# A change to a kernel

A Trainium2 kernel in raw Bass. Each change is traced through the code before it is run; then its result is given, and at the end why.

## The inputs

From the reference program:

~~~python
D_MODEL = 1024
BATCH = 1
SEQ = 512
DEPTH = 1
ROPE_THETA = 10000.0
NORM_EPS = 1e-6
Q_BLOCK = 128
DIFF_HEADS = 4
DIFF_HEAD_DIM = 64
DIFF_V_DIM = 2 * DIFF_HEAD_DIM
DIFF_WIDTH = DIFF_HEADS * DIFF_V_DIM
DIFF_QK_COLS = DIFF_HEADS * 2 * DIFF_HEAD_DIM
MLA_HEADS = 4
MLA_NOPE = 128
MLA_ROPE = 64
MLA_V = 128
MLA_Q_RANK = 384
MLA_KV_RANK = 256
MLA_WIDTH = MLA_HEADS * MLA_V
SPLIT_SIZES = (DIFF_QK_COLS, DIFF_QK_COLS, DIFF_WIDTH, DIFF_WIDTH,
               MLA_Q_RANK, MLA_KV_RANK, MLA_ROPE, MLA_WIDTH,
               D_MODEL, D_MODEL)
IN_COLS = sum(SPLIT_SIZES)
GRID_W = 64
CTX_LEN = 256
N_MIXERS = 2
N_HY_LAYERS = (DEPTH + N_MIXERS - 1) // N_MIXERS
N_ML_LAYERS = DEPTH // N_MIXERS
EPS = 1e-6
SHORT_W = 3
HY_EMB_BANDS = 16
HY_EMB_DIM = 1 + 2 * HY_EMB_BANDS
HY_FILTER_WIDTH = 64
HY_MAX_DECAY = math.log(1e-2) / 0.3
HY_MIN_DECAY = math.log(1e-2) / 1.5
ML_INNER = 2 * D_MODEL
ML_HEADS = 4
ML_HEAD_DIM = ML_INNER // ML_HEADS
ML_QKV_BLOCK = 4
def setup_inputs(seed=0):
    out = dict(first_inputs(seed))
    for name, value in second_inputs(seed + 1).items():
        if name != "x":
            out[name + "_2"] = value
    return out
def setup_inputs(seed=0):
    import zlib
    import numpy as np
    out = dict(_drawn_inputs(seed))
    spreads = {}
    factors = {'diff_lambda_q1': 8.0,
     'diff_lambda_k1': 5.835,
     'diff_lambda_q2': 200.0,
     'diff_lambda_k2': 2.683,
     'diff_subln': 4.235,
     'mla_q_norm': 8.0,
     'mla_kv_norm': 8.0,
     'mod_b_2': 3.383,
     'norm_g_2': 8.0,
     'final_g_2': 19.799,
     'hy_b_in_2': 8.0,
     'hy_sc_b_2': 8.0,
     'hy_f_b1_2': 8.0,
     'hy_f_b2_2': 7.698,
     'hy_f_b3_2': 7.082,
     'hy_freq_2': 8.0,
     'hy_b_out_2': 200.0,
     'ffn_conv_b_2': 59.027}
    for name, (base, spread) in spreads.items():
        noise = np.random.default_rng([zlib.crc32(name.encode()), seed]).standard_normal(out[name].shape)
        drawn = base * np.exp(spread * noise) if base else spread * noise
        out[name] = jnp.asarray(drawn.astype(out[name].dtype))
    for name, factor in factors.items():
        out[name] = (out[name] * factor).astype(out[name].dtype)
    return out
~~~

## The kernel

This version passes the check below. Parts that the changes do not touch are left out, as marked.

~~~python
from contextlib import ExitStack
import math
import numpy as np
import concourse.bass as bass
from concourse import mybir
F32 = mybir.dt.float32
BF16 = mybir.dt.bfloat16
F32R = mybir.dt.float32r
I32 = mybir.dt.int32
ALU = mybir.AluOpType
ACT = mybir.ActivationFunctionType
AX = mybir.AxisListType
P = 128
SEQ, D = 512, 1024
TT = SEQ // P
KD = D // P
# ... lines 17 to 20 left out
Q_RANK, KV_RANK = 384, 256
KQ, KKV = Q_RANK // P, KV_RANK // P
# ... lines 23 to 27 left out
ROWS, COLS = SEQ // 64, 64
TAPS = sorted(((r, c) for r in (-1, 0, 1) for c in (-1, 0, 1)), key=lambda t: t != (0, 0))
BANDS = 16
EMB = 1 + 2 * BANDS
FW = 64
RES = 4
NF = SEQ // RES
CH = 256
K_SPEC = (0, 1, 2, 3)
Z_SPEC = (4, 5, 6, 7)
P_BLOCK = (4, 3, 6, 1)
Q_BLOCK = (5, 0, 7, 2)
SLOT = 4096
LINE = 128
RING = 3
MASKED = 1e30
MOD_POOL_COLS = 128
MOD_POOL = 4 * D // MOD_POOL_COLS
MOD_DVE_COLS = 256
# ... lines 47 to 53 stand in the diff
UQ_W, UKV_W = 768, 1024
MOD_DVE = 2 * D // MOD_DVE_COLS
GATE_SUMS = 9
TWO_PI = 2.0 * math.pi
PI_1 = 6.28125
PI_2 = float(np.float32(np.round((TWO_PI - PI_1) * 2 ** 20) / 2 ** 20))
PI_3 = float(np.float32(TWO_PI - PI_1 - PI_2))
ROUNDER = 1.5 * 2.0 ** 23
PI_BELOW = float(np.nextafter(np.float32(math.pi), np.float32(0)))
SMALL = {}
_at = 0
for _name, _n in (("norm_in", KD), ("ident", P), ("norm_g1", KD), ("norm_g2", KD), ("q_norm", KQ), ("kv_norm", KKV),
                  ("hy_b_in", 24), ("hy_sc_w", 72), ("hy_sc_b", 24), ("conv_w", 9 * KF), ("conv_b", KF),
                  ("cond", KD), ("mod_b", 4 * KD), ("minus_t", TT), ("f_b", 3), ("freq", 1), ("subln", 1)):
# ... lines 68 to 72 left out
for _name, _n in (("pos_emb", SEQ), ("f_w1", FW), ("f_w2", FW), ("f_w3", 2 * FW)):
# ... lines 74 to 93 left out
NET_AFTER = (2, 4, 7)
# ... lines 95 to 97 left out
def build_program(nc, x_d, xT_d, pos_d, stream_d, mod_d, mod_b_d, small_d, early_d, rowed_d, masks_d,
# ... lines 99 to 101 left out
    def sem(name):
        if name not in sems:
            sems[name] = ctx.enter_context(nc.semaphore(name))
        return sems[name]
    with ctx:
# ... lines 107 to 119 left out
        def part(ap):
            pitch, n = ap.ap[0]
            first, column = divmod(ap.offset, pitch)
            a, b, twin = next(x for x in twins[ap.tensor.name] if x[0] <= column < x[1])
            return bass.AP(twin, first * (b - a) + column - a, [[b - a, n]] + [list(x) for x in ap.ap[1:]])
        x_sb = sb_twice("x_sb", [P, TT, D])
        hT = sb_twice("hT", [P, KD, SEQ])
# ... lines 127 to 136 left out
        modc = sb("modc", [P, 4 * KD])
        arena = sb_twice("arena", [P, 111 * 256], [(256 * a, 256 * b) for a, b in ((0, 44), (54, 70), (70, 111))])
        bank = [ctx.enter_context(nc.psum_tensor(f"bank{i}", [P, 512], F32))[:, :] for i in range(8)]
# ... lines 140 to 157 left out
        cqT = at(91, KQ * SEQ, KQ)
        ckv_low = at(89, 4096, KKV)[:, :, 0:SEQ]
        ckvT = at(71, KKV * SEQ, KKV)
# ... lines 161 to 169 left out
        rs_row = at(48, SEQ)
# ... lines 171 to 179 left out
        sgd = at(91, KD * SEQ, KD)
        sgm = at(32, KD * SEQ, KD)
# ... lines 182 to 190 left out
        norm_half = [at(79, 512)[0:1, :], row[0:1, SEQ:D]]
        decay = [at(62 + 2 * i, 512) for i in range(2)]
        def abs_tap(i, d):
            if i == 6:
                return row[:, SEQ:D] if d else at(85, 512)
# ... lines 196 to 198 left out
        h3T = row[:, 0:SEQ]
        rope_tmp = row[:, SEQ:D]
# ... lines 201 to 208 left out
        x0c = at(0, KD * SEQ, KD)
# ... lines 210 to 215 left out
        def y_high(k):
            return zT[:, k, 512:1024] if k < 4 else hT[:, k, :]
# ... lines 218 to 223 left out
        hid = at(0, KF * SEQ, KF)
        conv = [at(50 + 2 * i, 512) for i in range(2)]
        x_low = x_sb[:].rearrange("p a (b c) -> p (a b) c", c=SEQ)
        hT_low = at(54, KD * SEQ, KD)
        out_tok = [at(54 + 4 * i, D) for i in range(TT)]
        x4_squares = at(44, 512)
        hid_highs = at(70, 20 * SEQ, 20)
        def hid_high(k):
            return at(70 + 2 * k, 512) if k < 20 else hT[:, k - 20, :]
# ... lines 233 to 245 left out
        FIRST_UQ = len(pieces)
        pieces += [(C_UQ, j, "latq_done", 8) for j in range(KQ)]
# ... lines 248 to 307 left out
        def low_at(tag, k):
            return {"n1": 0, "n2": KD, "n3": 2 * KD}[tag] + k + 1
        NORM_BANK = (2, 1)
        LAST_BANK = 7
        N2_BANKS = (1, 2)
# ... lines 313 to 330 left out
        cq_low = chunk(C_UQ)[:, KQ * UQ_W:KQ * UQ_W + KQ * SEQ].rearrange("p (k t) -> p k t", k=KQ)
# ... lines 332 to 341 left out
        def _(sp):
            def load_chunk(c):
# ... lines 344 to 347 left out
                n = {C_UQ: KQ * UQ_W, C_UKV: KKV * UKV_W}.get(c, SLOT)
                sp.dma_start(chunk(c)[:, 0:n], stream_d[c][:, 0:n]).then_inc(sem(f"chunk_landed{slot_of(c)}"), 16)
            sp.dma_start(x_low[:, 0:2, :], xT_d[:, 0:2 * SEQ].rearrange("p (k t) -> p k t", k=2)).then_inc(sem("first_x_in"), 16)
            sp.dma_start(piece_parts(0)[0], stream_d[C_DQ][:, 0:PIECE]).then_inc(sem("first_weights_in"), 16)
            for p in range(1, PIECES):
                sp.dma_start(x_low[:, 2 * p:2 * p + 2, :],
                             xT_d[:, 2 * p * SEQ:(2 * p + 2) * SEQ].rearrange("p (k t) -> p k t", k=2)).then_inc(sem(f"first_landed{p}"), 16)
# ... lines 355 to 383 left out
        def _(pe):
            held = {}
            def take(b, name, count):
                if b in held and held[b] != (name, count):
                    pe.wait_ge(sem(held[b][0]), held[b][1])
                held[b] = (name, count)
            def product(out, pairs):
                for n, (l, r) in enumerate(pairs):
                    ins = nc.tensor.matmul(out, l, r, start=n == 0, stop=n == len(pairs) - 1)
                return ins
            def product3(out, lefts, rights, start=True, stop=True, terms=((0, 0), (0, 1), (1, 0))):
                passes = [(part(l[i]), part(r[j])) for i, j in terms
                          for l, r in zip(lefts, rights)]
                for n, (l, r) in enumerate(passes):
                    ins = nc.tensor.matmul(out, l, r, start=start and n == 0, stop=stop and n == len(passes) - 1)
                return ins
            def turn(b, blocks, first=0):
                for n, x in enumerate(blocks, first):
                    ins = nc.tensor.transpose(bank[b][0:x.shape[1], n * P:(n + 1) * P], x, ident)
                return ins
            def first_tiles(p, low_input, b0, name, tag, readers, turned, between=None, tile_end=None):
                turned(0)
# ... lines 406 to 411 stand in the diff
                            pe.wait_ge(sem("piece_high"), p + i + 1)
                        if k == 0:
                            take(b0 + i, *readers(i))
                        product3(bank[b0 + i], [(high[:, k, :],)], [(hT[:, k, :],)], start=k == 0, stop=False, terms=((0, 0),))
                    if k + 2 < KD:
                        turned(k + 2)
                if between:
                    between()
                for i in range(PIECES):
                    low, high = piece_parts(p + i)
                    pe.wait_ge(sem("piece_low"), p + i + 1)
                    for k in range(KD):
                        if i == 0:
                            pe.wait_ge(sem("input_split"), low_at(tag, k))
                        ins = product3(bank[b0 + i], [(high[:, k, :], low[:, k, :])], [(hT[:, k, :], low_input[:, k, :])],
                                       start=False, stop=k == KD - 1, terms=((0, 1), (1, 0)))
# ... lines 428 to 430 left out
            def split_tile(p, low_input, b, name, out, count):
                pe.wait_ge(sem("piece_low"), p + 1)
                take(b, out, count)
                low, high = piece_parts(p)
                product3(bank[b], [(high[:, k, :], low[:, k, :]) for k in range(KD)],
                         [(hT[:, k, :], low_input[:, k, :]) for k in range(KD)]).then_inc(sem(name), 1)
            def tok(k, m):
                return hT[:, k, m * P:(m + 1) * P]
# ... lines 439 to 445 left out
            def first_chunk():
                for q in range(PIECES):
                    low, high = piece_parts(q)
                    for i in range(2):
# ... lines 450 to 455 left out
                        for m in range(TT):
                            if k == 0:
                                take(4 + m, "rope_out", m + 1)
                            product3(bank[4 + m], [(tok(k, m),)], [(high[:, i * 512:(i + 1) * 512],)],
                                     start=k == 0, stop=False, terms=((0, 0),))
                    for i in range(2):
                        k = 2 * q + i
                        pe.wait_ge(sem("input_split"), low_at("n1", k))
                        for m in range(TT):
                            tokens = slice(m * P, (m + 1) * P)
                            product3(bank[4 + m], [(None, x_low[:, k, tokens])], [(high[:, i * 512:(i + 1) * 512], None)],
                                     start=False, stop=False, terms=((1, 0),))
                    pe.wait_ge(sem("piece_low"), q + 1)
                    for m in range(TT):
                        product3(bank[4 + m], [(tok(2 * q + i, m), None) for i in range(2)],
                                 [(None, low[:, i * 512:(i + 1) * 512]) for i in range(2)],
                                 start=False, stop=q == PIECES - 1, terms=((0, 1),)).then_inc(sem("in_done"), 1)
            def project_tokens(p, n_pieces, width, b0, name, held_by, inputs, high_part, low_part, by_tile=0,
                               between=None, last_between=None, in_parts=False):
                def piece_columns(b, q, m, a, n, first):
                    low, high = piece_parts(p + q)
                    tokens = slice(m * P, (m + 1) * P)
                    return product3(bank[b][:, a:a + n],
# ... lines 479 to 483 left out
                for q in range(n_pieces - by_tile):
                    pe.wait_ge(sem("piece_low"), p + q + 1)
                    inputs(q)
                    for m in range(TT):
                        if q == 0:
                            take(b0 + m, *held_by(m))
# ... lines 490 to 494 left out
                if by_tile:
                    pe.wait_ge(sem("piece_low"), p + n_pieces)
                    inputs(n_pieces - 1)
                for m in range(TT):
                    qs = range(n_pieces - by_tile, n_pieces)
                    if in_parts and m == TT - 1:
# ... lines 501 to 504 left out
                        take(LAST_BANK, "down_out", TT)
# ... lines 506 to 511 left out
            def hT_high(k):
                return hT[:, k, :]
# ... lines 514 to 523 left out
            def turn_roped(t):
                pe.wait_ge(sem("rope_out"), 4 * t + 4)
                for h in range(HEADS):
                    i = 4 * t + h
                    take(i % 4, "qk_out", i + 1)
                    turn(i % 4, [roped[t][:, m, h * P:(h + 1) * P] for m in range(TT)]).then_inc(sem("qk_turned"), 1)
            pe.wait_ge(sem("constants_in"), 64)
            turn_roped(0)
            input_chunk(3, LAT_W)
            input_chunk(4, LAT_W)
            turn_roped(1)
            def turn_latents(m):
                if m == 2:
                    pe.wait_ge(sem("kr_ready"), 1)
                    take(0, "lat_out", 2)
                    turn(0, [kr2[:, t, :] for t in range(TT)]).then_inc(sem("lat_turned"), 1)
                    pe.wait_ge(sem("lat_scaled"), 1)
                if m == 3:
                    pe.wait_ge(sem("lat_scaled"), 2)
                for i in ((), (), range(KQ), range(KQ, KQ + KKV))[m]:
                    take((i + 1) % 4, "lat_low", i + 1 + (i >= KQ))
                    turn((i + 1) % 4, [lat[:, t, i * P:(i + 1) * P] for t in range(TT)]).then_inc(sem("lat_turned"), 1)
            project_tokens(20, 4, 512, 4, "dgate_done", lambda m: ("dgate_out", m + 1), lambda q: None, hT_high, x_low_k,
                           last_between=turn_latents)
            def two_parts(piece, k, s):
                low, high = piece
                return (high[:, k, s], low[:, k, s]) if k is not None else (high[:, s], low[:, s])
            pe.wait_ge(sem("lat_low"), KQ)
            uq = [piece_parts(FIRST_UQ + k) for k in range(KQ)]
            for m in range(TT):
                tokens = slice(m * P, (m + 1) * P)
                take(4 + m, "qr_out", m + 1)
                pairs = ([(cqT[:, k, tokens], cq_low[:, k, tokens]) for k in range(KQ)],
                         [two_parts(w, None, slice(512, 768)) for w in uq])
                product3(bank[4 + m][:, 0:256], *pairs, stop=False, terms=((0, 0), (1, 0)))
                if m == 0:
                    pe.wait_ge(sem("lat_low"), KQ + 1)
                    pe.wait_ge(sem("piece_low"), FIRST_UQ + KQ - 1)
                product3(bank[4 + m][:, 0:256], *pairs, start=False, terms=((0, 1),)).then_inc(sem("latq_done"), 1)
            pe.wait_ge(sem("piece_low"), FIRST_UQ + KQ)
            for h in range(HEADS):
                take(4 + h, "qn_out", h + 1)
                product3(bank[4 + h], [two_parts(w, None, slice(h * P, (h + 1) * P)) for w in uq],
                         [(cqT[:, k, :], cq_low[:, k, :]) for k in range(KQ)]).then_inc(sem("latq_done"), 1)
            pe.wait_ge(sem("lat_low"), KQ + 1 + KKV)
            pe.wait_ge(sem("piece_low"), FIRST_UKV + 1)
            ukv = [piece_parts(FIRST_UKV + j) for j in range(2)]
            for h in range(HEADS):
                if h == 2:
                    pe.wait_ge(sem("qr_out"), TT)
                    for b in range(2):
                        take(b, "qrT_out", b + 1)
                        turn(b, [qr[:, m, b * P:(b + 1) * P] for m in range(TT)]).then_inc(sem("qr_turned"), 1)
                take(4 + h, "latk_out", h + 1)
                product3(bank[4 + h], [two_parts(ukv[0], k, slice(h * P, (h + 1) * P)) for k in range(KKV)],
                         [(ckvT[:, k, :], ckv_low[:, k, :]) for k in range(KKV)]).then_inc(sem("latk_done"), 1)
            pe.wait_ge(sem("constants_in"), 64)
            def scores(u):
# ... lines 582 to 589 left out
                for b in (0, 2, 4) if latent else range(5):
                    take(b, "exp_out", done)
# ... lines 592 to 618 left out
            def fill(u, qs=range(PIECES), last=True):
                b = FILL_BANK[u]
                if 0 in qs:
                    take(b, "fill_out", u + 1)
                if u < 4:
                    tokens = slice(u * P, (u + 1) * P)
                    lefts = [(hT[:, k, tokens], x_low[:, k, tokens]) for k in range(KD)]
# ... lines 626 to 630 left out
                    for q in qs:
                        pe.wait_ge(sem("piece_high"), FIRST_MGATE + q + 1)
                        two = slice(2 * q, 2 * q + 2)
                        product3(bank[b], lefts[two], rights[two], start=q == 0, stop=False, terms=((0, 0), (1, 0)))
                    if not last:
                        return
                    pe.wait_ge(sem("piece_low"), FIRST_MGATE + 4)
                    ins = product3(bank[b], lefts, rights, start=False, terms=((0, 1),))
                else:
                    pe.wait_ge(sem("piece_low"), FIRST_GATE + u - 4 + 1)
                    low, high = piece_parts(FIRST_GATE + u - 4)
                    ins = product3(bank[b], [(high[:, k, :], low[:, k, :]) for k in range(KD)],
                                   [(hT[:, k, :], x_low[:, k, :]) for k in range(KD)])
                ins.then_inc(sem("fill_done"), 1)
            def values(u, between=None):
                latent, h = u >= HEADS, u % HEADS
                p1 = probs1[u % 2]
                def turn_probs(i):
                    b = 5 + i % 2
                    pe.wait_ge(sem("probs_ready"), 4 * u + i + 1)
                    take(b, "pT_out", 4 * u + i + 1)
                    turn(b, [p1[:, OFF[i] + j * P:OFF[i] + (j + 1) * P] for j in range(i + 1)]).then_inc(sem("p_turned"), 1)
                def weigh(i):
                    pe.wait_ge(sem("pT_out"), 4 * u + i + 1)
                    v = mv if latent else dv
                    if i == 0:
                        take(7, "o_read", u + 1)
# ... lines 658 to 672 left out
            def turn_output(u):
                pe.wait_ge(sem("o_ready"), u + 1)
                take(6, "oT_out", u + 1)
                turn(6, [o_tok[u % 2][:, m, :] for m in range(TT)]).then_inc(sem("o_turned"), 1)
            def gate_tile(i, part=None):
                p, b = FIRST_GATE + 4 + i, i % 4
                if part is None:
# ... lines 680 to 682 left out
                pairs = ([(high[:, k, :], low[:, k, :]) for k in range(KD)],
                         [(hT[:, k, :], x_low[:, k, :]) for k in range(KD)])
                if part == 0:
                    pe.wait_ge(sem("piece_high"), p + 1)
                    take(b, "gate_out", i + 1)
                    product3(bank[b], *pairs, stop=False, terms=((0, 0),))
                else:
                    pe.wait_ge(sem("piece_low"), p + 1)
                    product3(bank[b], *pairs, start=False, terms=((0, 1), (1, 0))).then_inc(sem("gate_done"), 1)
            scores(0)
            pe.wait_ge(sem("piece_low"), FIRST_UKV + 2)
            for m in range(TT):
# ... lines 695 to 697 left out
                take(MV_BANK[m], "latk_out", HEADS + m + 1)
                product3(mv_bank(m), [(ckvT[:, k, tokens], ckv_low[:, k, tokens]) for k in range(KKV)],
# ... lines 700 to 710 left out
            values(UNITS - 1, lambda part: gate_tile(0, part))
            turn_output(UNITS - 3)
            def net_layer(i, b):
                take(b, "net_read", i + 1)
                w = early[0:(EMB, FW, FW)[i], EARLY[f"f_w{i + 1}"]]
                if i:
                    pe.wait_ge(sem("net_out"), i)
# ... lines 718 to 721 left out
            for i in range(1, 12):
# ... lines 723 to 725 left out
                if i in NET_AFTER:
                    net_layer(NET_AFTER.index(i), 4)
            for i in range(2 * KD):
# ... lines 729 to 732 left out
                if i % 2 == 0:
                    pe.wait_ge(sem("piece_low"), FIRST_PD + i // 2 + 1)
                low, high = piece_parts(FIRST_PD + i // 2)
                c = slice(i % 2 * P, (i % 2 + 1) * P)
                take(d, "merge_out", i + 1)
                product3(bank[d], [(high[:, k, c], low[:, k, c]) for k in range(HEADS)],
                         [(o[0][:, k, :], o[1][:, k, :]) for k in range(HEADS)]).then_inc(sem("merge_done"), 1)
            def modulation():
                pe.wait_ge(sem("mod_summed"), 16 * KD)
                pe.wait_ge(sem("subln_ready"), 2)
                take(3, "modc_read", 1)
# ... lines 744 to 747 left out
            def abs_norm(n):
# ... lines 749 to 751 left out
                take(b, "norm_read", n + 1)
                nc.tensor.matmul(bank[b][0:1, :], st(ONE), abs_sum[n], start=True, stop=True).then_inc(sem("norm_done"), 1)
            def wo_tile(i):
# ... lines 755 to 757 left out
                for k in range(KD):
                    low, high = piece_parts(p + k // 2)
                    c = slice(512 * (k % 2), 512 * (k % 2) + 512)
                    lefts.append((hT[:, k, tokens], sgd[:, k, tokens]))
                    rights.append((high[:, c], low[:, c]))
                take(wo_bank(i), "wo_out", i + 1)
                if m == 0:
                    for k in range(KD):
# ... lines 766 to 769 left out
                        product3(out, lefts[k:k + 1], rights[k:k + 1], start=k == 0, stop=False, terms=((0, 0),))
                    for low_left in (1, 0):
                        for k in range(KD):
                            if low_left and n == 0:
                                pe.wait_ge(sem("sgd_low"), k + 1)
                            if not low_left and k % 2 == 0:
                                pe.wait_ge(sem("piece_low"), p + k // 2 + 1)
                            ins = product3(out, lefts[k:k + 1], rights[k:k + 1], start=False,
                                           stop=low_left == 0 and k == KD - 1, terms=((low_left, 1 - low_left),))
                    ins.then_inc(sem("wo_done"), 1)
                elif m < TT - 1:
                    product3(out, lefts, rights).then_inc(sem("wo_done"), 1)
                else:
                    for q in range(PIECES):
                        two = slice(2 * q, 2 * q + 2)
                        ins = product3(out, lefts[two], rights[two], start=q == 0, stop=q == PIECES - 1)
                        ins.then_inc(sem("wo_piece" if q < PIECES - 1 else "wo_done"), 1)
            def filter_tile(i):
# ... lines 788 to 792 left out
                h3 = part(h3T[:, t * P:(t + 1) * P])
                for d in range(2):
                    b = 4 + 2 * (i % 2) + d
                    c = slice(512 * d, 512 * d + 512)
                    take(b, "taps_scaled", i + 1)
                    nc.tensor.matmul(bank[b], h3, part(wout_high[n][:, c]), start=True, stop=False)
                    ins = nc.tensor.matmul(bank[b], h3, part(wout[n][:, c]), start=False, stop=True)
# ... lines 800 to 825 left out
            def taps_spectrum(c):
# ... lines 827 to 831 left out
                i = K_SPEC[c]
                take(1, "spec_y_copied", i + 1)
                transform(1, [table(2)], even, odd)
                take(0, "spec_read", i + 1)
                transform(0, [table(0)], even, odd)
                take(2, "spec_copied", i + 1)
                transform(2, [table(1), table(3)], even, odd)
                take(3, "spec_read", i + 1)
                transform(3, [table(1), minus_3], odd, even)
            def z_spectrum(c):
                pe.wait_ge(sem("zT_out"), 2 * c + 2)
                z = lambda res: zT[:, res, c * CH:(c + 1) * CH]
                for b, res in ((1, 2), (0, 0), (3, 3), (2, 1)):
                    take(b, "spec_read", Z_SPEC[c] + 1)
# ... lines 846 to 859 stand in the diff
                def block(k, m):
                    return turn(N2_BANKS[k], [x_norm[:, m, k * P:(k + 1) * P]], m)
                if k >= 2:
                    if k == TT:
                        pe.wait_ge(sem("n2_scaled"), TT + 1)
                    turn_normed("n2", x_norm, k, N2_BANKS)
                    return
                if k == 0:
                    pe.wait_ge(sem("n2_scaled"), TT - 1)
                    for j, b in enumerate(N2_BANKS):
                        take(b, "n2_high", j + 1)
                        for m in range(TT - 1):
                            block(j, m)
                    pe.wait_ge(sem("n2_scaled"), TT)
                block(k, TT - 1).then_inc(sem("n2_turned"), 1)
# ... lines 875 to 877 left out
            first_tiles(FIRST_HYZ, x_low, 4, "hyz_done", "n2", lambda i: ("hyz_conv", i + 1),
# ... lines 879 to 883 left out
            def turn_z(c):
                pe.wait_ge(sem("z_ready"), c + 1)
                take(7, "zT_out", c + 1)
                z = z_buf[c % 2].rearrange("p (m r) -> p r m", r=RES)
                turn(7, [z[:, res, :] for res in range(RES)]).then_inc(sem("z_turned"), 1)
            def inverse(i):
# ... lines 890 to 894 left out
                take(b, "y_out", i + 1)
# ... lines 896 to 941 left out
            def turn_n3(k):
# ... lines 943 to 945 left out
                if k == 0:
                    for m in range(TT - 1):
                        pe.wait_ge(sem("n3_scaled"), m + 1)
                        for j, b in enumerate(N3_BANKS):
                            take(b, "n3_high", j + 1)
# ... lines 951 to 965 left out
            with nc.tensor.Fori(0, 2 * KF - first, 8) as done:
                for t in range(8):
                    i = first + t
                    pe.wait_ge(sem("piece_low"), done + (FIRST_UP + i + 1))
# ... lines 970 to 974 left out
                    product3(bank[i % 8], [(high[:, k, :], low[:, k, :]) for k in range(KD)],
                             [(hT[:, k, :], hT_low[:, k, :]) for k in range(KD)]).then_inc(sem("up_done"), 1)
# ... lines 977 to 982 left out
        def _(act):
            def wait(name, count):
                act.wait_ge(sem(name), count)
            def copy(out, in_):
                return nc.scalar.activation(out, in_, ACT.Copy)
            def split_high(p, past=0):
                if p == 0:
                    wait("first_weights_in", 16)
                    for k in range(2):
                        s = slice(k * 512, (k + 1) * 512)
                        low, high = piece_parts(p)
                        copy(part(high[:, s]), low[:, s]).then_inc(sem("piece_high" if k else "half_high"), 1)
# ... lines 995 to 1005 left out
                copy(part(high), low).then_inc(sem("piece_high"), 1)
# ... lines 1007 to 1026 left out
            def net_out(i):
                wait("net_angle", i + 1)
                rows = slice(0, FW if i < 2 else P)
                nc.scalar.activation(net[0][rows, :], net[1][rows, :], ACT.Sin).then_inc(sem("net_out"), 1)
                if i == 2:
                    wait("net_out", 3)
                    copy(part(h3T), net[0]).then_inc(sem("net_out"), 1)
            def input_out(i):
# ... lines 1035 to 1038 left out
                nc.scalar.activation(dst, src, ACT.Identity, scale=st(RS + m)).then_inc(sem("in_out"), 1)
            def qk_out(i):
                wait("qk_turned", i + 1)
                if i < 4:
                    ins = nc.scalar.activation(qT[:, i, :], bank[i], ACT.Identity, scale=-DIFF_SCALE)
# ... lines 1044 to 1067 left out
            for k in range(KQ):
                split_high(FIRST_UQ + k)
# ... lines 1070 to 1074 left out
            for i in range(KQ + KKV):
                if i == 1:
                    copy(krT, bank[0]).then_inc(sem("lat_out"), 1)
                if i == KQ:
# ... lines 1079 to 1081 left out
                if i < KQ:
                    ins = nc.scalar.activation(part(cqT[:, i, :]), b, ACT.Identity, scale=sm("q_norm", i))
                else:
                    ins = nc.scalar.activation(part(ckvT[:, i - KQ, :]), b, ACT.Identity, scale=sm("kv_norm", i - KQ))
# ... lines 1086 to 1088 left out
            for h in range(HEADS):
                wait("latq_done", TT + h + 1)
                nc.scalar.activation(qn[:, h, :], bank[4 + h], ACT.Identity, scale=-MLA_SCALE).then_inc(sem("qn_out"), 1)
            split_high(FIRST_UKV + 1)
            for h in range(HEADS):
                wait("latk_done", h + 1)
                copy(kn[:, h, :], bank[4 + h]).then_inc(sem("latk_out"), 1)
                if h == 1:
                    for b in range(2):
                        wait("qr_turned", b + 1)
                        nc.scalar.activation(qrT[:, b, :], bank[b], ACT.Identity, scale=-MLA_SCALE).then_inc(sem("qrT_out"), 1)
# ... lines 1100 to 1128 left out
            def fill_out(u):
                wait("fill_done", u + 1)
                if u < TT:
                    ins = nc.scalar.activation(mgate[:, u, :], bank[FILL_BANK[u]], ACT.Identity, scale=st(RS + u))
# ... lines 1133 to 1142 left out
            def output_out(u):
                wait("o_turned", u + 1)
                if u >= HEADS:
                    copy(dv[:, u % HEADS, :], bank[6])
                    copy(part(qn[:, u % HEADS, :]), bank[6]).then_inc(sem("oT_out"), 1)
# ... lines 1148 to 1150 left out
                nc.scalar.activation(kT[:, u, :], bank[6], ACT.Identity, scale=st(SUBLN))
                nc.scalar.activation(part(qT[:, u, :]), bank[6], ACT.Identity, scale=st(SUBLN)).then_inc(sem("oT_out"), 1)
# ... lines 1153 to 1165 left out
                if u == HEADS:
                    nc.scalar.activation(mgate, mgate, ACT.Silu).then_inc(sem("gates_ready"), 1)
                if u + 1 < UNITS:
                    exps(u + 1)
                    if u < HEADS:
                        output_squares(u)
                for p in GATE_PIECES[u]:
                    split_high(FIRST_GATE + p)
                if u >= 2:
                    output_out(u - 2)
                if u + 1 < UNITS:
                    fill_out(u + 1)
            act.dma_start(early, early_d).then_inc(sem("early_in"), 16)
            split_high(FIRST_GATE + 6)
            split_high(FIRST_GATE + 7)
            wait("mod_pool_done", MOD_POOL)
            for i in range(12):
                if i - 2 in NET_AFTER:
                    net_out(NET_AFTER.index(i - 2))
                split_high(FIRST_GATE + 8 + i)
                wait("gate_scaled", i + 1 + (i >= 6))
                dst = sgd[:, 4 + i, :] if i < 4 else sgm[:, i - 4, :]
                nc.scalar.activation(dst, bank[i % 4], ACT.Sigmoid).then_inc(sem("gate_out"), 1)
                if i in (1, 2):
                    output_out(UNITS - 3 + i)
                if i == 6:
                    wait("gate_scaled", 7)
                    nc.scalar.activation(sgd[:, 0:4, :], sgd[:, 0:4, :], ACT.Sigmoid).then_inc(sem("gates_ready"), 1)
            act.dma_start(norm_row, rows_d[0:1, :].partition_broadcast(P).rearrange("p a d -> p (a d)")).then_inc(sem("norm_row_in"), 16)
            wait("o_ready", UNITS)
            wait("mod_spilled", 16 * MOD_POOL // 2)
            act.dma_start(bias_row, rows_d[3:4, :]).then_inc(sem("filter_rows_in"), 16)
            wait("gate_done", 12)
            for m in range(TT):
                act.dma_start(x_sb[:, m, :], x_d[m * P:(m + 1) * P, :]).then_inc(sem(f"x_in{m}"), 16)
            split_high(FIRST_PD + 4)
            wait("mod_dve_done", MOD_DVE)
# ... lines 1203 to 1208 left out
            def wout_split(n):
                wait("wout_sum", 2 * n + 2)
                copy(part(wout_high[n]), wout[n]).then_inc(sem("wout_high"), 1)
            for d in range(KD):
# ... lines 1213 to 1217 left out
                copy(part(hT[:, d, :]), sgd[:, d, :]).then_inc(sem("sgd_high"), 1)
# ... lines 1219 to 1275 left out
            wait("x1w_ready", TT - 1)
            square(x_norm[:, TT - 1, 0:512], LEFT2, "x1w_left", 0)
            square_x1w(TT - 1)
            def spec_first(n):
                if n:
                    wait("spec_read", n)
                wait("spec_done", 4 * n + 1)
                copy(spec_y, bank[1]).then_inc(sem("spec_y_copied"), 1)
            def spec_second(n):
                wait("spec_done", 4 * n + 3)
                out, b = (spec_cg, 2) if n in K_SPEC else (spec_v, 3)
                copy(out, bank[b]).then_inc(sem("spec_copied"), 1)
            def spec_copy(n):
                spec_first(n)
                spec_second(n)
# ... lines 1291 to 1297 stand in the diff
            spec_second(0)
            last_low, last_high = piece_parts(FIRST_HYZ + 3)
            chunk_landed(act, pieces[FIRST_HYZ + 3][0], 0)
            wait(*piece_done(FIRST_HYZ + 3 - PIECES))
            copy(part(last_high[:, 0:KD // 2, :]), last_low[:, 0:KD // 2, :])
            wait("modc_ready", 1)
            wait("wo_done", 2 * TT)
            high_out("n2", 0, N2_BANKS, range(2))
            copy(part(last_high[:, KD // 2:KD, :]), last_low[:, KD // 2:KD, :]).then_inc(sem("piece_high"), 1)
            high_out("n2", 0, N2_BANKS, range(2, 3))
            abs_out(6)
            high_out("n2", 0, N2_BANKS, range(3, 5))
            abs_out(7)
            high_out("n2", 0, N2_BANKS, range(5, KD))
            spec_copy(1)
            def hy_out(dst, b, tile, name):
                nc.scalar.activation(dst, bank[b], ACT.Identity, scale=sm("hy_sc_w", 24 + tile),
                                     bias=hy_mid[:, tile:tile + 1]).then_inc(sem(name), 1)
                nc.scalar.activation(bank[b], bank[b], ACT.Identity, bias=sm("hy_b_in", tile)).then_inc(sem(name), 1)
# ... lines 1317 to 1329 left out
            def y_high_out(k):
# ... lines 1331 to 1335 left out
                copy(part(y_high(k)), x0c[:, k, :]).then_inc(sem("y_high"), 1)
# ... lines 1337 to 1394 left out
            def hid_high_out(j):
# ... lines 1396 to 1398 left out
                copy(part(hid_high(j)), hid[:, j, :]).then_inc(sem("hid_high"), 1)
            def up_step(j, past=0):
                split_high(FIRST_UP + 2 * j + 4, past)
                if j >= 2:
                    wait("hid_out", past + (j - 1))
                    copy(part(hid_highs)[:, past + (j - 2), :], hid[:, past + (j - 2), :]).then_inc(sem("hid_high"), 1)
# ... lines 1405 to 1443 left out
        def _(pool):
            steps = [0]
            def wait(name, count):
                pool.wait_ge(sem(name), count)
# ... lines 1448 to 1491 left out
            def subtract(low, high):
                return nc.gpsimd.tensor_tensor(part(low), low, part(high), ALU.subtract)
            def split_low(p, past=0):
                wait("piece_high", past + (p + 1))
                subtract(*piece_parts(p)).then_inc(sem("piece_low"), 1)
# ... lines 1497 to 1503 left out
            for j in range(MOD_POOL):
# ... lines 1505 to 1522 left out
                if j == ROOTS_AFTER[0]:
# ... lines 1524 to 1526 left out
                for h in range(HEADS):
                    if j == ROOTS_AFTER[1 + h]:
# ... lines 1529 to 1566 left out
            for d in range(KD):
                wait("sgd_high", d + 1)
                subtract(sgd[:, d, :], hT[:, d, :]).then_inc(sem("sgd_low"), 1)
# ... lines 1570 to 1575 left out
            wait("piece_low", WO_BY_DVE + 1)
# ... lines 1577 to 1648 left out
            def up_step(j, past=0):
                split_low(FIRST_UP + 2 * j + 4, 2 * past)
                if j >= 2:
                    wait("hid_high", past + (j - 1))
                    low = hid[:, past + (j - 2), :]
                    nc.gpsimd.tensor_tensor(part(hid)[:, past + (j - 2), :], low, part(hid_highs)[:, past + (j - 2), :],
# ... lines 1655 to 1675 left out
        def _(dve):
            steps = [0]
            V = nc.vector
            def wait(name, count):
                dve.wait_ge(sem(name), count)
# ... lines 1681 to 1684 left out
            def split_low(p):
                wait("piece_high", p + 1)
                low, high = piece_parts(p)
                V.tensor_tensor(part(low), low, part(high), ALU.subtract).then_inc(sem("piece_low"), 1)
# ... lines 1689 to 1705 left out
            link(V.memset(row[:, 0:SEQ], 1.0))
            wait("gain_in", 16)
            for p in range(PIECES):
                for k in (2 * p, 2 * p + 1):
# ... lines 1710 to 1713 left out
                    V.tensor_scalar(part(hT[:, k, :]), x_low[:, k, :], sm("norm_in", k), None, ALU.mult).then_inc(sem("n1_high"), 1)
                for k in (2 * p, 2 * p + 1):
                    wait("n1_high", k + 1)
                    V.scalar_tensor_tensor(out=part(x_low[:, k, :]), in0=x_low[:, k, :], scalar=sm("norm_in", k),
                                           in1=part(hT[:, k, :]), op0=ALU.mult, op1=ALU.subtract).then_inc(sem("input_split"), 1)
# ... lines 1719 to 1738 left out
            def net_layer(i):
                wait("net_done", i + 1)
                if i:
                    wait("net_out", i)
# ... lines 1743 to 1812 left out
            wait("qk_turned", 8)
            rope_key().then_inc(sem("kr_ready"), 1)
            wait("roots", TT + 2)
            for s, (a, n) in enumerate(((0, Q_RANK), (Q_RANK, KV_RANK))):
                for m in range(TT):
                    ins = V.tensor_scalar(lat[:, m, a:a + n], lat[:, m, a:a + n], st(RS_L + 4 * s + m), None, ALU.mult)
                ins.then_inc(sem("lat_scaled"), 1)
            for k in range(KQ - 1):
                split_low(FIRST_UQ + k)
            def split_last_uq(s):
                p = FIRST_UQ + KQ - 1
                wait("piece_high", p + 1)
                low, high = piece_parts(p)
                return V.tensor_tensor(part(low[:, s]), low[:, s], part(high[:, s]), ALU.subtract)
            for i in range(KQ + KKV):
                high, low, norm = (cqT, cq_low, sm("q_norm", i)) if i < KQ else (ckvT, ckv_low, sm("kv_norm", i - KQ))
                k = i % KQ
                if i == KQ:
                    split_last_uq(slice(512, UQ_W)).then_inc(sem("lat_low"), 1)
                wait("lat_out", i + 2 if i else 1)
                V.scalar_tensor_tensor(out=part(low[:, k, :]), in0=bank[(i + 1) % 4], scalar=norm, in1=part(high[:, k, :]),
                                       op0=ALU.mult, op1=ALU.subtract).then_inc(sem("lat_low"), 1)
            split_last_uq(slice(0, 512)).then_inc(sem("piece_low"), 1)
            for m in range(TT):
                wait("latq_done", m + 1)
                if m:
                    wait("qr_out", m)
                rope_tile(qr[:, m, :], bank[4 + m][:, 0:256], m, 4, 64 * (m % 2)).then_inc(sem("qr_out"), 1)
            split_low(FIRST_UKV)
            split_low(FIRST_UKV + 1)
            V.tensor_scalar(st(SUBLN), sm("subln", 0), 1.0 - LAMBDA_INIT, None, ALU.mult).then_inc(sem("subln_ready"), 1)
            V.tensor_reduce(st(GROUP, KD), ident.rearrange("p (g b) -> p b g", b=KD), AX.X, ALU.add).then_inc(sem("subln_ready"), 1)
            def maxima(u):
                latent = u >= HEADS
                base, maps = 32 * (u % 2), 1 if latent else 2
                wait("scores_done", u + 1)
# ... lines 1849 to 1900 left out
            def split_output(u):
# ... lines 1902 to 1904 left out
                V.tensor_tensor(part(low), low, part(high), ALU.subtract).then_inc(sem("oT_low"), 1)
# ... lines 1906 to 1930 left out
            for p in range(FIRST_GATE + 6, FIRST_PD + 4):
# ... lines 1932 to 1936 left out
                if p - FIRST_GATE == SGD_AFTER:
                    wait("fill_out", UNITS)
                    first_four = sgd[:, 0:4, :]
                    V.tensor_tensor(first_four, first_four, rs_row.unsqueeze(1).broadcast_to([P, 4, SEQ]),
# ... lines 1941 to 1943 left out
                if p - FIRST_GATE - 8 in NET_AFTER:
                    net_layer(NET_AFTER.index(p - FIRST_GATE - 8))
                if p - FIRST_GATE in MOD_AFTER:
                    mod_chunk(MOD_EARLY + MOD_AFTER.index(p - FIRST_GATE))
            wait("net_out", 4)
            V.tensor_tensor(part(h3T[FW:P, :]), net[0][FW:P, :], part(h3T[FW:P, :]), ALU.subtract).then_inc(sem("h3_ready"), 1)
# ... lines 1950 to 1965 left out
            def modulation():
                wait("modc_done", 1)
                by_tile = lambda ap: ap.rearrange("p (b t) -> p b t", t=TT)
                V.tensor_tensor(by_tile(modc[:]), bank[3][:, 0:4 * KD].rearrange("p (t b) -> p b t", b=KD),
                                by_tile(small[:, SMALL["mod_b"]]), ALU.add).then_inc(sem("modc_read"), 1)
                wait("modc_read", 1)
                for s, name in enumerate(("norm_g1", "norm_g2")):
                    c = modc[:, (2 * s + 1) * KD:(2 * s + 2) * KD]
                    ins = V.scalar_tensor_tensor(out=c, in0=c, scalar=1.0, in1=small[:, SMALL[name]], op0=ALU.add, op1=ALU.mult)
                ins.then_inc(sem("modc_ready"), 1)
# ... lines 1976 to 2033 left out
            wait("piece_low", WO_BY_DVE)
# ... lines 2035 to 2053 left out
            scale_taps(6)
            scale_taps(7)
            weigh_x1(3, slice(0, 512))
            add_wo(7)
            weigh_x1(3, slice(512, D))
            scale_n2(1)
            scale_n2(2)
            wait("spec_done", 1)
            V.tensor_copy(spec_y, bank[1]).then_inc(sem("spec_y_copied"), 1)
            scale_n2(3)
            def input_full(tag, s, banks, x, ks=range(KD)):
                for k in ks:
                    wait(f"{tag}_high", k + 1)
                    V.tensor_scalar(x[:, k, :], bank[banks[k % len(banks)]], modc[:, (2 * s + 1) * KD + k:(2 * s + 1) * KD + k + 1],
# ... lines 2068 to 2074 stand in the diff
                ins.then_inc(sem("dve_step"), 1)
                return steps[0]
            def after(n):
                dve.wait_ge(sem("dve_step"), n)
            def halves(ap):
                return ap.rearrange("p (a c) -> p a c", a=2)
            def even_residues(n):
                wait("spec_y_copied", n + 1)
                wait("spec_done", 4 * n + 2)
                V.tensor_tensor(spec_bf, bank[0], spec_y, ALU.subtract)
                return step(V.tensor_tensor(bank[0], bank[0], spec_y, ALU.add))
            def taps_even(c):
                even = even_residues(K_SPEC[c])
                wait("spec_copied", K_SPEC[c] + 1)
# ... lines 2089 to 2177 left out
            def short_conv(out, b, tile):
                w = lambda t: sm("hy_sc_w", 24 * t + tile)
                link(V.scalar_tensor_tensor(out=out[:, 1:SEQ], in0=bank[b][:, 0:SEQ - 1], scalar=w(0), in1=out[:, 1:SEQ],
                                            op0=ALU.mult, op1=ALU.add))
                return V.scalar_tensor_tensor(out=out[:, 0:SEQ - 1], in0=bank[b][:, 1:SEQ], scalar=w(2), in1=out[:, 0:SEQ - 1],
                                              op0=ALU.mult, op1=ALU.add)
            def hyz_conv(i):
                wait("hyz_out", 2 * i + 2)
                short_conv((x1c, vc)[i % 2], hyz_bank(i), (8, 16)[i % 2] + i // 2).then_inc(sem("hyz_conv"), 1)
            def hyx_conv(i):
                wait("hyx_out", 2 * i + 2)
                short_conv(x0c[:, i, :], hyx_bank(i), i).then_inc(sem("hyx_conv"), 1)
            def inverse_out(i):
                wait("y_done", i + 1)
                wait("hyx_conv", i + 1)
                x = x0c[:, i, :].rearrange("p (m r) -> p m r", r=RES)
# ... lines 2194 to 2201 stand in the diff
                if k in (0, 2):
                    taps_ab(0, k // 2)
                if 3 <= k < 7:
                    taps_cd(0, k - 3)
            add_abs(6)
            add_abs(7)
            input_low("n2", x_low)
            bias_tap(1)
            taps_groups(1)
            hyz_conv(0)
            hyz_conv(1)
            taps_groups(2)
            hyz_conv(2)
            hyz_conv(3)
# ... lines 2216 to 2227 left out
            link(V.tensor_scalar(st(RNORM, KD), st(RNORM, KD), 2.0 / (2 * SEQ), None, ALU.mult))
# ... lines 2229 to 2344 left out
def _times():
    return np.concatenate([np.arange(res, SEQ, RES) for res in range(RES)])
def _filter_constants():
    t = np.linspace(0.0, 1.0, SEQ, dtype=np.float32)
    w = (2.0 * math.pi * np.arange(SEQ, dtype=np.float32) / SEQ).astype(np.float32)
# ... lines 2350 to 2355 left out
def _transform_tables():
    t = _times().astype(np.int64).reshape(1, RES, P)
    k = np.arange(NF, dtype=np.int64).reshape(NF, 1, 1)
    angle = np.pi * ((2 * k + 1) * t % (4 * SEQ)) / (2 * SEQ)
    both = np.stack([np.cos(angle), np.sin(angle)])
# ... lines 2361 to 2366 left out
def kernel(**inputs):
# ... lines 2368 to 2423 left out
    for name, v, n in (("norm_in", a["norm_in"][0], KD), ("norm_g1", a["norm_g_2"][0, 0], KD),
                       ("norm_g2", a["norm_g_2"][0, 1], KD), ("q_norm", a["mla_q_norm"][0], KQ),
# ... lines 2426 to 2450 left out
    arrays = {
        "x_in": a["x"][0], "xT_in": a["x"][0].T.reshape(KD, P, SEQ).transpose(1, 0, 2).reshape(P, KD * SEQ), "pos_in": np.ascontiguousarray(a["positions"][0].reshape(TT, P).T.astype(np.int32)),
# ... lines 2453 to 2459 left out
    out = nc.dram_tensor("y_out", (SEQ, D), F32, kind="ExternalOutput").ap()
    spill = nc.dram_tensor("x_spill", (SEQ, D), F32, kind="Internal").ap()
    rs_row = nc.dram_tensor("rs_row", (1, SEQ), F32, kind="Internal").ap()
# ... lines 2463 to 2466 left out
    return r.results[0]["y_out"].reshape(1, SEQ, D)
~~~

## The check

Each version is built for the chip and then run in the instruction-level simulator with its race detector on. The run must end, and the outputs must be finite and agree with the reference within bounds. A version can fail by a data race, a semaphore race, a deadlock, NaN or inf, wrong values, a read of memory that it has not written, or a refusal by the build. The simulator fills memory that was never written with NaN and refuses most reads of bytes that still belong to an earlier tile.

## Change 1, to the kernel above

~~~diff
--- before.py
+++ after.py
@@ -47,7 +47,7 @@
 MOD_EARLY = 3
 MOD_AFTER = (9, 13, 16, 17, 19)
 SGD_AFTER = 13
-ROOTS_AFTER = (10, 19, 21, 23, 25)
+ROOTS_AFTER = (10, 20, 22, 24, 26)
 PAUSE_AFTER = 16
 RS_ROW_AFTER = 19
 GATE_PIECES = ((), (), (0,), (1,), (2,), (3,), (4, 5), ())
@@ -406,6 +406,8 @@
                 turned(1)
                 for k in range(KD):
                     pe.wait_ge(sem(f"{tag}_high"), k + 1)
+                    if tag == "n2" and k == 0:
+                        pe.wait_ge(sem("n2_full"), 1)
                     for i in range(PIECES):
                         low, high = piece_parts(p + i)
                         if k == (KD // 2 if tag == "n2" and i == PIECES - 1 else 0):
@@ -846,14 +848,14 @@
                     transform(b, [table(res)], z, z)
             def turn_normed(tag, src, k, banks):
                 if k >= len(banks):
-                    pe.wait_ge(sem(f"{tag}_full"), k - len(banks) + 1)
+                    pe.wait_ge(sem(f"{tag}_full"), k - len(banks) + 1 + (tag == "n2"))
                 b = banks[k % len(banks)]
                 take(b, f"{tag}_high", k + 1)
                 turn(b, [src[:, m, k * P:(k + 1) * P] for m in range(TT)]).then_inc(sem(f"{tag}_turned"), 1)
             pe.wait_ge(sem("tables_in"), 32)
             taps_spectrum(0)
             def second_spectrum():
-                pe.wait_ge(sem("n2_full"), KD)
+                pe.wait_ge(sem("n2_full"), KD + 1)
                 taps_spectrum(1)
                 abs_norm(1)
             def turn_n2(k):
@@ -1291,7 +1293,8 @@
             def high_out(tag, s, banks, ks=range(KD)):
                 for k in ks:
                     wait(f"{tag}_turned", k + 1)
-                    nc.scalar.activation(part(hT[:, k, :]), bank[banks[k % len(banks)]], ACT.Identity,
+                    n = SEQ // 2 if tag == "n2" and k == 0 else SEQ
+                    nc.scalar.activation(part(hT[:, k, 0:n]), bank[banks[k % len(banks)]][:, 0:n], ACT.Identity,
                                          scale=modc[:, (2 * s + 1) * KD + k:(2 * s + 1) * KD + k + 1],
                                          bias=modc[:, 2 * s * KD + k:2 * s * KD + k + 1]).then_inc(sem(f"{tag}_high"), 1)
             split_high(FIRST_HYZ + 2)
@@ -2068,7 +2071,7 @@
                                     modc[:, 2 * s * KD + k:2 * s * KD + k + 1], ALU.mult, ALU.add).then_inc(sem(f"{tag}_full"), 1)
             def input_low(tag, x, ks=range(KD)):
                 for k in ks:
-                    wait(f"{tag}_full", k + 1)
+                    wait(f"{tag}_full", k + 1 + (tag == "n2"))
                     V.tensor_tensor(part(x[:, k, :]), x[:, k, :], part(hT[:, k, :]), ALU.subtract).then_inc(sem("input_split"), 1)
             def step(ins):
                 steps[0] += 1
@@ -2194,8 +2197,11 @@
                 y = bank[inverse_bank(i)].rearrange("p (r m) -> p m r", r=RES)
                 V.scalar_tensor_tensor(out=x, in0=y, scalar=st(RNORM + i), in1=x, op0=ALU.mult,
                                        op1=ALU.mult).then_inc(sem("y_out"), 1)
+            wait("modc_ready", 1)
+            wait("n2_turned", 1)
+            V.tensor_scalar(part(hT[:, 0, SEQ // 2:SEQ]), bank[N2_BANKS[0]][:, SEQ // 2:SEQ], modc[:, KD:KD + 1], modc[:, 0:1],
+                            ALU.mult, ALU.add).then_inc(sem("n2_full"), 1)
             taps_even(0)
-            wait("modc_ready", 1)
             for k in range(KD):
                 wait(f"x_in{k // 2}", 48)
                 input_full("n2", 0, N2_BANKS, x_low, (k,))
~~~

### Trace

1. The hunks in order.
 - `ROOTS_AFTER` goes from (10, 19, 21, 23, 25) to (10, 20, 22, 24, 26). It sets the Pool loop indices `j` at which the roots for the four heads run.
 - `first_tiles` on PE gains `pe.wait_ge(sem("n2_full"), 1)` at k = 0 for tag n2.
 - `turn_normed` waits one higher on `n2_full`.
 - `second_spectrum` waits for `KD + 1` instead of `KD`.
 - `high_out` on ACT covers only columns 0:256 of hT[:, 0, :] and of bank 1 for n2, k = 0.
 - `input_low` waits one higher on `n2_full`.
 - DVE gains a `tensor_scalar` from bank 1 columns 256:512 into hT[:, 0, 256:512], incrementing `n2_full`. It stands before `taps_even(0)`, and the `modc_ready` wait moves up with it.

2. `ROOTS_AFTER`. `MOD_POOL = 4 * D // MOD_POOL_COLS` = 4096/128 = 32, so j runs from 0 to 31. The values 20, 22, 24 and 26 are all reached, once each, in rising order. Could the delay close a cycle? The bodies at lines 1529 to 1566 are left out. The printed lines show only that the head work comes one chunk later, and no printed line makes chunk 19, 21, 23 or 25 depend on it. Nothing found here.

3. The new count of `n2_full`. DVE makes all printed increments: the half tile gives 1, then `input_full` for k = 0..7 gives 2..9. The waits, in turn:
 - `turn_normed`, k = 2, bank 1: 2 - 2 + 1 + 1 = 2, which means that the half tile and the full tile 0 have both read bank 1. Correct.
 - k = 3, bank 2: 3, full tile 1. Correct.
 - k = 7, bank 2: 7, full tile 5, the previous user of bank 2. Correct.
 - `second_spectrum`: 9, all eight full tiles. Correct.
 - `input_low`, k = 0: 2; k = 7: 9. Correct.
 The n3 tag adds `False`, that is 0. One engine makes the increments in program order, so no wait is met by a different increment. The count closes.

4. Can the early DVE wait deadlock? DVE now stops at `wait("n2_turned", 1)` before `taps_even(0)`. PE raises it with `block(k, TT - 1).then_inc(sem("n2_turned"), 1)` in `turn_n2(0)`, after `n2_scaled` reaches TT. `scale_n2(3)` stands earlier on DVE.
 Before that, PE must pass `take(1, ...)` and `take(2, ...)`, whose last holders in `taps_spectrum(0)` are `("spec_y_copied", 1)` and `("spec_copied", 1)`. The first comes from DVE's `V.tensor_copy(spec_y, bank[1])`, earlier in its program, and the second from ACT's `spec_second(0)`. Neither needs `taps_even(0)`.
 `spec_read` holds banks 0 and 3, which `turn_n2(0)` does not take. ACT's `high_out` waits on `modc_ready`, `wo_done` and `n2_turned`, none of which comes from `taps_even(0)`. Lines 875 to 877 are left out. On the printed lines no cycle appears.

5. The write of hT[:, 0, 256:512] by DVE. Could PE still be reading hT in `wo_tile`? `n2_turned` rises on a PE transpose issued after the output-projection matmuls, and the Trainium skill's TensorE page, "Matmul & The Clock Gate", says that matmuls start and complete in program order. Those reads are therefore over. Pool's reads of hT end with `sgd_low`, which `wo_tile` waited for at n = 0. This closes.

6. Who reads the new half? PE at k = 0 waits `n2_high` ≥ 1 for columns 0:256 and `n2_full` ≥ 1 for columns 256:512 before `product3`. `input_low` for k = 0 waits `n2_full` ≥ 2. Both halves are written before either read, and ACT and DVE write disjoint columns of hT.

7. Operands. Scale `modc[:, KD:KD + 1]` and bias `modc[:, 0:1]` equal ACT's slices at s = 0, k = 0: 8:9 and 0:1. DVE has one PSUM tensor input and an SBUF output through `part`, all legal. The formula mult then add matches `scale * in + bias`. The values are right apart from any collision.

8. Bank 1 itself. `N2_BANKS = (1, 2)`, so `banks[0]` on ACT and `bank[N2_BANKS[0]]` on DVE are one bank. ACT reads columns 0:256 after `wait("n2_turned", 1)`. DVE reads columns 256:512 after `wait("modc_ready", 1)` and `wait("n2_turned", 1)`. Is one read ordered after the other?
 DVE's new lines do not wait on `n2_high`, the increment that ACT's read makes. ACT's lines ahead of its read wait on `modc_ready`, `wo_done` and `n2_turned`, never on `n2_full`. The earlier DVE wait inside `input_full`, `wait(f"{tag}_high", k + 1)`, comes after the new instruction. So the same increment releases both.

9. Do disjoint columns make that safe? The Trainium skill's PSUM page says no. VectorE and ScalarE accesses to one bank and 32-partition quadrant at once raise `PSUM_COLLISION`, reads against reads included and disjoint columns included, with wrong data for the readers. Both reads span all 128 partitions, so every quadrant is shared. Splitting the tile by columns leaves both engines in one bank. The finding stands.

10. Could timing keep them apart? ACT reaches its read after the half copy of `last_high`; DVE gets there after `scale_n2(3)`. Both then block on `n2_turned`, or one comes later by chance. No semaphore fixes which, so an order-based detector sees an unordered pair on any schedule. Where the printed lines have two engines read one bank elsewhere, a semaphore separates them: `lat_out` before the low part of cqT, `spec_y_copied` before `even_residues`, `n2_high` before `input_full`.

11. Remaining places. `input_full` for k = 0 rereads bank 1 after `n2_high` 1, and the new read precedes it on DVE. The next PE write of bank 1 waits for `n2_full` 2. Neither adds a fault.

12. Weighing. Counts, deadlock, coverage and operands close. What remains is the unordered ACT and DVE access to PSUM bank 1, present on every schedule. Any doubt is whether the detector counts two reads as a bank conflict. The forecast is a failure reported as a data race, in the form of a PSUM bank conflict between `high_out` and the new `tensor_scalar`.

Verdict before the run: it fails with a data race (chance of passing: 22 in 100).

### Result

The version failed with a data race.

~~~text
PsumBankConflict: PSUM bank conflict (core 0): Activation READ(bank1) and the earlier DVE READ(bank1) both use PSUM bank 1, partitions 0-31, and nothing orders them: the earlier instruction is DVE instruction #486 and engine Activation is only synchronized with DVE instructions through #484.
Prior Instruction I-8076 : DVE TensorScalarPtr wait:S[n2_turned]>=1 out=[dt.float32r@hT_parts_50_set+256:[[4096, 128], [1, 256]]] in=[dt.float32@bank1_set+256:[[512, 128], [1, 256]], dt.float32@modc_set+8:[[32, 128], [1, 1]], dt.float32@modc_set:[[32, 128], [1, 1]]] op0=AluOpType.mult reverse0=False op1=AluOpType.add reverse1=False apply_transpose=False is_tensor_scalar_addr=False is_scalar_tensor_tensor=False is_tensor_tensor_scan=False negate_second_output=False  update:S[n2_full]++1
Current Instruction I-5655 : ACT Activation wait:S[n2_turned]>=1 out=[dt.float32r@hT_parts_50_set:[[4096, 128], [1, 256]]] in=[dt.float32@bank1_set:[[512, 128], [1, 256]], dt.float32@modc_set:[[32, 128], [1, 1]], dt.float32@modc_set+8:[[32, 128], [1, 1]], 0] func=ActivationFunctionType.Identity  update:S[n2_high]++1
~~~

## Trying a fix

Steps 8 and 9 found it: I-5655 is the ACT read in `high_out`, I-8076 is the new DVE read (#486), both wait only for `n2_turned` 1, and ACT is synchronized with DVE through #484. Waiting for `n2_high` 1 orders DVE second, as `input_full` already does.

~~~diff
--- before.py
+++ after.py
@@ -2199,5 +2199,5 @@
                                        op1=ALU.mult).then_inc(sem("y_out"), 1)
             wait("modc_ready", 1)
-            wait("n2_turned", 1)
+            wait("n2_high", 1)
             V.tensor_scalar(part(hT[:, 0, SEQ // 2:SEQ]), bank[N2_BANKS[0]][:, SEQ // 2:SEQ], modc[:, KD:KD + 1], modc[:, 0:1],
                             ALU.mult, ALU.add).then_inc(sem("n2_full"), 1)
~~~

`n2_high` 1 is raised by the ACT read, which itself follows the transposes, so DVE keeps its order after PE and gains one after ACT. No count changes. The new risk is a cycle, since DVE now waits for ACT before `taps_even(0)`; ACT's printed waits before tile 0 need nothing from there, though left-out lines leave some doubt. A second fault hidden behind the first is possible, so a pass is likely but not sure. Chance of passing: 87 in 100.

The patched version passed the check.

The run confirms that ordering DVE's read behind ACT's cures the fault in the simulator; the patched version was not run on a chip. The split by columns and its counts stay; what is given up is the overlap of the two half-tile reads. "Both wait only for `n2_turned` 1" holds for the two waits in the message; in the code DVE also has `wait("modc_ready", 1)`, and ACT waits for `modc_ready` and `wo_done`.

## Why change 1 failed

The rule comes from the Trainium skill's PSUM page and from the message: two engines may not use one bank and quadrant at once, reads and disjoint columns included. Before the change, DVE first read this tile in `input_full`, after `wait(f"{tag}_high", k + 1)`, and that wait kept it behind ACT.

On a chip (not run) the page gives `PSUM_COLLISION`, status 1004 and wrong read data when the reads overlap; one increment can release both, so they may overlap.

The trace in hindsight. The forecast was right. Step 8 decided it, and step 9 supplied the rule.

Step 10 is false where it lists "`spec_y_copied` before `even_residues`" as two engines' reads of one bank kept apart. `spec_y` is copied from `bank[1]`, while `even_residues` uses `bank[0]` and `spec_y`; that wait guards the SBUF copy. The other two examples hold.

The recounted `n2_full` values (1, then 2 to 9) and modc slices 8:9 and 0:1 are right. The result settles step 12's doubt: the checker does count two reads.

Steps 2 and 4 rested partly on left-out lines. The patched version passed with the new `ROOTS_AFTER` and with a DVE wait before `taps_even(0)`, so neither fails there; no run tested `ROOTS_AFTER` alone.

To carry over. When a change splits the evacuation of one PSUM tile between ScalarE and VectorE by columns, check for a semaphore between the two reads: disjoint columns of one bank and quadrant still collide.
